# A change to a kernel

A Trainium2 kernel in raw Bass. Each change is traced through the code before it is run; then its result is given, and at the end why.

## The inputs

From the reference program:

~~~python
D_MODEL = 1024
BATCH = 1
SEQ = 128
DEPTH = 2
DEC_BATCH = 1
DEC_SEQ = 512
PAST_LEN = 128
GRID_W = 64
H_A = 6
DA = 32
V_A = 2 * DA
W_B = 256
CONV_W = 3
H_C = 6
NOPE_C = 64
ROPE_C = 32
QK_C = NOPE_C + ROPE_C
V_C = 64
Q_RANK = 192
KV_RANK = 128
IN_COLS = 2 * H_A * 2 * DA + H_A * V_A + 3 * W_B + Q_RANK + KV_RANK + ROPE_C
MIX_W = H_A * V_A + W_B + H_C * V_C
D_FF = 2816
N_EXPERTS = 8
TOP_K = 2
MOE_FF = 1024
N_DENSE = (DEPTH + 1) // 2
N_MOE = DEPTH // 2
ROPE_THETA = 10000.0
Q_BLOCK = 128
EPS = 1e-6
F32 = jnp.float32
kernel_name = 'hybrid_diffattn_shortconv_mla_denoise_step'
~~~

The reference program's inputs, by name, type and shape:

~~~text
x_prompt: float32 [1, 128, 1024]
x_sample: float32 [1, 512, 1024]
cache_diff_k: float32 [1, 2, 128, 6, 2, 32]
cache_diff_v: float32 [1, 2, 128, 6, 64]
cache_mla_ckv: float32 [1, 2, 128, 128]
cache_mla_krope: float32 [1, 2, 128, 32]
c: float32 [1, 1024]
c_ctx: float32 [1024]
w_ada: float32 [2, 1024, 6144]
b_ada: float32 [2, 6144]
norm_mix: float32 [2, 1024]
norm_ffn: float32 [2, 1024]
w_in: float32 [2, 1024, 2272]
qnorm_a: float32 [2, 32]
knorm_a: float32 [2, 32]
lambda_q1: float32 [2, 32]
lambda_k1: float32 [2, 32]
lambda_q2: float32 [2, 32]
lambda_k2: float32 [2, 32]
subln_a: float32 [2, 64]
conv_w: float32 [2, 3, 256]
conv_b: float32 [2, 256]
norm_qa: float32 [2, 192]
w_qb: float32 [2, 192, 576]
norm_kva: float32 [2, 128]
w_kb: float32 [2, 128, 384]
w_vb: float32 [2, 128, 384]
qnorm_c: float32 [2, 96]
knorm_c: float32 [2, 96]
w_out: float32 [2, 1024, 1024]
ffn_w_gate: float32 [1, 1024, 2816]
ffn_w_up: float32 [1, 1024, 2816]
ffn_w_down: float32 [1, 2816, 1024]
router_w: float32 [1, 1024, 8]
moe_w_gate: float32 [1, 8, 1024, 1024]
moe_w_up: float32 [1, 8, 1024, 1024]
moe_w_down: float32 [1, 8, 1024, 1024]
~~~

## The kernel

This version passes the check below. Parts that the changes do not touch are left out, as marked.

~~~python
import math
from contextlib import ExitStack
import numpy as np
import concourse.bass as bass
from concourse import mybir
P = 128
D_MODEL, KC = 1024, 8
CTX, LAT = 128, 512
TOK = CTX + LAT
NT = TOK // P
HALF = TOK // 2
DEPTH = 2
HEADS = 6
DA, VA_W = 32, 64
NOPE, ROPE_W = 64, 32
QK = NOPE + ROPE_W
Q_RANK, KV_RANK = 192, 128
QR = Q_RANK // 2
A_W = HEADS * 2 * DA
W_B = 256
C_W = Q_RANK + KV_RANK + ROPE_W
IN_COLS = 3 * A_W + 3 * W_B + C_W
B_COL = 3 * A_W
C_COL = B_COL + 3 * W_B
D_FF, EXPERTS, MOE_FF = 2816, 8, 1024
GRID_W = 64
EPS = 1e-6
KEYS = 5 * P
KT_TILES = 6
RAW_SLOTS = 4
UNIT = 2048
ADA_COLS = UNIT // KC
ADA_UNITS = 6 * D_MODEL // ADA_COLS
N_ADA = DEPTH * ADA_UNITS
U_CONV, U_QKV, U_LATENT, U_OUT, U_FFN = 0, 3, 11, 12, 16
# ... lines 36 to 39 left out
FFN_UNITS = [DENSE_ROUNDS * ROUND + 2 * TAIL_PAIRS + 4, EXPERTS * ROUND]
LAYER_U = [0, U_FFN + FFN_UNITS[0]]
SMALL_W = HEADS * QK * 2 + 2 * A_W
R_MIX, R_FFN, R_BADA, R_CW, R_CB, R_QA, N_ROWS = 0, 8, 16, 64, 70, 72, 74
# ... lines 44 to 49 stand in the diff
    for v in range(u):
        r = v - LAYER_U[1] if v >= LAYER_U[1] else v
# ... lines 52 to 57 stand in the diff
    def then(self, instruction):
        self.n += 1
        instruction.then_inc(self.sem, 1)
        self.engine.wait_ge(self.sem, self.n + self.offset)
    def begin(self, offset):
        self.start, self.offset = self.n, offset
        return self.n
    def end(self, start, per, trips):
        assert self.n - start == per, (self.n - start, per)
        self.n, self.offset = start + per * trips, 0
def trunk_program(nc, I, O):
    f32, f32r = mybir.dt.float32, mybir.dt.float32r
    ALU, ACT, AX = mybir.AluOpType, mybir.ActivationFunctionType, mybir.AxisListType
    nc_base = (nc.sbuf_base + 31) // 32 * 32
    ctx = ExitStack()
    with ctx:
        def at(name, shape, offset, dt=f32):
            return nc.alloc_sbuf_tensor_at(name, shape, dt, offset=nc_base + offset)
        OFF_X, OFF_RAW, OFF_SPLIT, OFF_H = 0, 20480, 53248, 86016
        OFF_R = OFF_H + 40960
        OFF_QC, OFF_E, OFF_OB = OFF_R + 35328, OFF_R + 46848, OFF_R + 62208
        OFF_U = OFF_R + 67328
        OFF_CN = OFF_U + 3200
        OFF_S = OFF_R + 77568
        xT = at("xT", [P, KC, TOK], OFF_X)
        raw = [at(f"raw{i}", [P, UNIT], OFF_RAW + i * UNIT * 4) for i in range(RAW_SLOTS)]
# ... lines 84 to 90 stand in the diff
        CKT = [at(f"CKT{i}", [P, 2, P], OFF_CT + 3072 * i + 2048, f32r) for i in range(2)]
# ... lines 92 to 106 stand in the diff
        sqn = at("sqn", [P, HEADS * QK], OFF_U)
        CC = at("CC", [P, KV_RANK + ROPE_W], OFF_U + 2560)
# ... lines 109 to 119 stand in the diff
        AT = at("AT", [P, 2, TOK], OFF_R + 66560)
        RW = at("RW", [P, KC * EXPERTS], OFF_R + 71680)
        RWS = at("RWS", [P, 2, KC * EXPERTS], OFF_R + 71936, f32r)
# ... lines 123 to 133 left out
        def small(name, width, dt=f32):
            t = at(name, [P, width], s_off[0], dt)
            s_off[0] += -(-width * 4 // 32) * 32
            return t
        ident, ones = small("ident", P), small("ones", P)
        MOD = small("MOD", DEPTH * 48 * 2)[:, :].rearrange("p (l m v) -> p l m v", l=DEPTH, v=2)
        GS = small("GS", DEPTH * 2 * KC * 2)[:, :].rearrange("p (l n k v) -> p l n k v", l=DEPTH, n=2, v=2)
        VEC = small("VEC", DEPTH * N_ROWS)[:, :].rearrange("p (l r) -> p l r", l=DEPTH)
        ROPE = small("ROPE", 4 * 64)[:, :].rearrange("p (t s d) -> p t s d", t=4, s=2)
        GR = small("GR", DEPTH * G_W)[:, :].rearrange("p (l g) -> p l g", l=DEPTH)
        CSIL = small("CSIL", 2 * KC)[:, :].rearrange("p (v k) -> p k v", v=2)
        LAM, LTMP = small("LAM", DEPTH), small("LTMP", DEPTH * 2)
# ... lines 146 to 164 stand in the diff
        S = {n: ctx.enter_context(nc.semaphore(n)) for n in names}
        raw_ready = [ctx.enter_context(nc.semaphore(f"raw_ready{i}")) for i in range(RAW_SLOTS)]
        set_free = [S["setA_free"], S["setB_free"]]
        block = ctx.enter_context(nc.Block())
# ... lines 169 to 273 left out
        def _(pool):
# ... lines 275 to 313 left out
                nc.gpsimd.tensor_tensor(tail, tail, scratch, ALU.add).then_inc(S["roped"], 1)
            pool.wait_ge(S["setup_done"], 1)
            pool.wait_ge(S["iota_ready"], 8)
            stores = 0
            for l in range(DEPTH):
                for m in range(2 * NT):
                    g, t = m // NT, m % NT
                    buf = QA if g == 0 else KA
                    pool.wait_ge(S["normed"], l * 21 + m + 1)
                    gain_rope(l, buf[:, t, :].rearrange("p (g d) -> p g d", d=DA), t, 2 * HEADS, DA,
                              (G_QA, G_KA)[g], rope_a[:, :].rearrange("p (g d) -> p g d", d=DA), t > 0)
                    if g == 1 and t == 0:
                        pool.wait_ge(S["roped"], l * 21 + NT + 1)
# ... lines 327 to 345 stand in the diff
                stores += 32
                tiles = [(i % 2, i // 2) for i in range(2 * NT)] + [(1, NT)]
                for i, (k, t) in enumerate(tiles):
# ... lines 349 to 354 stand in the diff
                    gain = GR[:, l, G_SUB:G_SUB + VA_W].unsqueeze(1).broadcast_to([P, HEADS, VA_W])
                    nc.gpsimd.tensor_tensor(v, v, gain, ALU.mult).then_inc(S["subln_gained"], 1)
            for t in range(NT):
                pool.wait_ge(S["y_storedA"], t + 1)
                pool.wait_ge(S["y_storedB"], t + 1)
                dst = O["y_prompt"][0] if t == 0 else O["y_sample"][0, (t - 1) * P:t * P]
                pool.dma_start(dst, xn[:, t, :]).then_inc(S["stores"], 16)
                stores += 16
            pool.wait_ge(S["stores"], stores)
# ... lines 364 to 370 left out
        def mixer_act(A, act, l, base, split_hi, squares, nsq, root):
            act.wait_ge(S["unit_used"], base + 1)
            A.copy(UU[:, :, :].rearrange("p c (h n) -> p (c h) n", h=2), PS[:, 0:4, 0:HALF]).then_inc(S["setA_free"], 1)
# ... lines 374 to 376 left out
            act.wait_ge(set_free[0], products_before(base, 0) + 2)
            if l:
# ... lines 379 to 385 stand in the diff
            for g in range(4):
                split_hi(base + U_QKV + 2 * g + 2)
                for t in range(NT):
                    m = g * NT + t
                    if t < NT - 1:
# ... lines 391 to 397 stand in the diff
                        squares(dst, A_W).then_inc(S["nsq_ready"], 1)
                        nsq[0] += 1
# ... lines 400 to 405 left out
            act.wait_ge(S["proj_free"], l * 20 + 20)
            for t in range(NT):
                ssq = SSC[:, 2 * (t % 2):2 * (t % 2) + 2]
                squares(CN[:, t, 0:Q_RANK], Q_RANK, accum=ssq[:, 0:1]).then_inc(S["act"], 1)
                act.wait_ge(S["act"], 3 * (l * NT + t) + 1)
                A.activation(sqn[:, 0:KV_RANK], CN[:, t, Q_RANK:Q_RANK + KV_RANK], ACT.Square,
                             accum_out=ssq[:, 1:2]).then_inc(S["act"], 1)
                act.wait_ge(S["act"], 3 * (l * NT + t) + 2)
                A.activation(ssq[:, 0:1], ssq[:, 0:1], ACT.Identity, bias=eps[:, :], scale=1.0 / Q_RANK)
                A.activation(ssq[:, 1:2], ssq[:, 1:2], ACT.Identity, bias=eps[:, :], scale=1.0 / KV_RANK).then_inc(
                    S["act"], 1)
                act.wait_ge(S["act"], 3 * (l * NT + t) + 3)
# ... lines 418 to 425 stand in the diff
                if t < NT:
                    for j in range(2):
                        A.activation(CQT[t % 2][:, 0, j, :], bank[0:QR, j * P:(j + 1) * P], ACT.Identity,
                                     scale=VEC[0:QR, l, R_QA + j:R_QA + j + 1])
                A.copy(CKT[t % 2][:, 0, :], bank[:, 2 * P:3 * P]).then_inc(S["ct_hi"], 1)
            turned_hi(0)
            for t in range(KT_TILES):
                if t + 1 < KT_TILES:
                    turned_hi(t + 1)
                act.wait_ge(S["lat_ready"], l * KT_TILES + t + 1)
                if t < NT:
                    A.copy(QC[:, t, :, :].rearrange("p h d -> p (h d)").rearrange("p (a n) -> p a n", a=2),
                           PS[:, 2:4, 0:288]).then_inc(S["lat_q"], 1)
# ... lines 439 to 445 stand in the diff
                    nsq[0] += 1
                act.wait_ge(S["lat_k"], l * KT_TILES + t + 1)
                squares(KCn[:, t, :, :], HEADS * QK, HEADS).then_inc(S["nsq_ready"], 1)
                nsq[0] += 1
# ... lines 450 to 509 stand in the diff
            for t in range(NT):
                squares(QA[:, t, :], A_W).then_inc(S["nsq_ready"], 1)
# ... lines 512 to 634 left out
        def mixer_dve(V, dve, ch, l, base, split_lo, sums, finish, refine, nsq):
# ... lines 636 to 657 left out
            def turned_lo(t):
                dve.wait_ge(S["ct_hi"], l * KT_TILES + t + 1)
                bank = PS[:, t % 2, :]
# ... lines 661 to 665 left out
                V.tensor_tensor(CKT[t % 2][:, 1, :], bank[:, 2 * P:3 * P], CKT[t % 2][:, 0, :].bitcast(f32),
                                ALU.subtract).then_inc(S["ct_lo"], 1)
            turned_lo(0)
# ... lines 669 to 677 stand in the diff
                sums(HEADS, QK, (S["normed"], n))
# ... lines 679 to 753 stand in the diff
            V.tensor_tensor(MIX[:, 1, 3:5, :], CONV[:, :, :], MIX[:, 0, 3:5, :].bitcast(f32), ALU.subtract).then_inc(
                S["conv_lo"], 1)
            for t in range(NT + 1):
                if t < NT:
                    sums(HEADS, VA_W, (S["subln_done"], l * NT + t - 1) if t > 1 else (S["normed"], (l + 1) * 21))
                if t:
                    finish(QA[:, t - 1, :].rearrange("p (h e) -> p h e", e=VA_W)).then_inc(S["subln_done"], 1)
# ... lines 761 to 831 left out
        def _(dve):
# ... lines 833 to 859 left out
            V.tensor_reduce(LTMP[:, :].rearrange("p (l i) -> p l i", l=DEPTH), LB[:, :, 0:4:2, :], op=ALU.add,
                            axis=AX.X).then_inc(S["lam_summed"], 1)
# ... lines 862 to 865 left out
            dve.wait_ge(S["lam_exp"], 1)
            for l in range(DEPTH):
                l_init = 0.8 - 0.6 * math.exp(-0.3 * l)
                ch.then(V.tensor_tensor(LAM[:, l:l + 1], LTMP[:, 2 * l + 1:2 * l + 2], LTMP[:, 2 * l:2 * l + 1],
                                        ALU.subtract))
# ... lines 871 to 880 stand in the diff
                    ins = V.tensor_tensor(GS[:, l, norm, :, :], GS[:, l, norm, :, :], g, ALU.mult)
                    if l == 1 and norm == 1:
                        ins.then_inc(S["mod_ready"], 1)
                    else:
                        ch.then(ins)
            dve.wait_ge(S["mod_ready"], 1)
# ... lines 887 to 903 left out
                V.tensor_scalar(s_, s_, 1.0 / d, EPS, ALU.mult, ALU.add).then_inc(S["nsq_used"], 1)
# ... lines 905 to 988 left out
        def mixer_pe(T, pe, l, base, turn, product):
# ... lines 990 to 1014 left out
            def turn_c(t):
# ... lines 1016 to 1025 left out
                turn(PS[:, t % 2, 2 * P:3 * P], kv).then_inc(S["ct_turned"], 1)
            pe.wait_ge(S["split_lo"], base + U_LATENT + 1)
            qw = HEADS * QK
            passes = ((0, 0), (1, 0), (0, 1))
            turn_c(0)
            for t in range(KT_TILES):
                if t + 1 < KT_TILES:
                    turn_c(t + 1)
# ... lines 1034 to 1040 stand in the diff
                            for a, w in passes:
                                T.matmul(PS[:, 2 + hf, 0:288], CQT[t % 2][:, a, j, :],
                                         WL[0:QR, w, j * qw + hf * 288:j * qw + (hf + 1) * 288],
                                         start=(j == 0 and a == 0 and w == 0), stop=(j == 1 and w == 1))
                for i in range(2):
                    for a, w in passes:
                        ins = T.matmul(PS[:, 4 + i, 0:A_W], CKT[t % 2][:, a, :],
                                       WL[:, w, 2 * qw + i * A_W:2 * qw + (i + 1) * A_W],
                                       start=(a == 0 and w == 0), stop=(w == 1))
# ... lines 1050 to 1132 stand in the diff
                if i == 0:
                    pe.wait_ge(S["subln_gained"], l * NT + t + 1)
                if w >= 2:
                    pe.wait_ge(S["mix_lo"], l * 10 + w - 1)
                for c in range(3):
                    src = QA[:, t, c * P:(c + 1) * P] if i == 0 else OC[:, t, c * P:(c + 1) * P]
# ... lines 1139 to 1183 left out
        def _(pe):
            T = nc.tensor
            def turn(out, in_):
                return T.transpose(out, in_, ident[0:in_.shape[0], 0:in_.shape[0]])
# ... lines 1188 to 1208 left out
            pe.wait_ge(S["small_loaded"], 16 * (2 + 6 * DEPTH))
            for l in range(DEPTH):
                turn(PS[:, 2, l * P:(l + 1) * P], VR[:, l, :])
            turn(PS[:, 2, 2 * P:2 * P + 2 * KC], CR[:, :]).then_inc(S["vec_turned"], 1)
            pe.wait_ge(S["silu_c"], 1)
            per = ADA_COLS // P
# ... lines 1215 to 1228 stand in the diff
                for norm in range(2):
                    q = 2 * l + norm
                    for kc in range(KC):
# ... lines 1232 to 1269 left out
def kernel(**inputs):
# ... lines 1271 to 1273 left out
    arrays, I, O = {}, {}, {}
# ... lines 1275 to 1277 left out
        I[name] = nc.dram_tensor("in_" + name, a.shape, mybir.dt.from_np(a.dtype), kind="ExternalInput").ap()
    table = rope_table()
    arrays["in_rope"] = table
    I["rope"] = nc.dram_tensor("in_rope", table.shape, mybir.dt.float32, kind="ExternalInput").ap()
    for name, shape in _OUTPUTS:
        O[name] = nc.dram_tensor("out_" + name, shape, mybir.dt.float32, kind="ExternalOutput").ap()
# ... lines 1284 to 1286 left out
~~~

## The check

Each version is built for the chip and then run in the instruction-level simulator with its race detector on. The run must end, and the outputs must be finite and agree with the reference within bounds. A version can fail by a data race, a semaphore race, a deadlock, NaN or inf, wrong values, a read of memory that it has not written, or a refusal by the build. The simulator fills memory that was never written with NaN and refuses most reads of bytes that still belong to an earlier tile.

## Change 1, to the kernel above

~~~diff
--- before.py
+++ after.py
@@ -44,6 +44,10 @@
 G_QA, G_KA, G_SUB, G_KV, G_QC, G_KC, G_W = 0, 32, 64, 128, 256, 352, 448
 M_SHIFT1, M_SCALE1, M_GATE1, M_SHIFT2, M_SCALE2, M_GATE2 = 0, 8, 16, 24, 32, 40
 NORMS = 31
+ITEMS = 2 * HEADS * NT
+A_ITEMS = HEADS * NT
+SCORES = 3 * HEADS * NT
+TURNS = 9 * HEADS
 TILE_ORDER = [1, 2, 3, 4, 0]
 def products_before(u, parity=None):
     n = 0
@@ -52,6 +56,21 @@
         if (r < U_QKV or r >= U_OUT) and (parity is None or v % 2 == parity):
             n += 1
     return n
+def score_of(j, c):
+    return 2 * j + c if j < A_ITEMS else A_ITEMS + j
+def comps_of(j):
+    return 2 if j < A_ITEMS else 1
+def groups_of(h):
+    return 6 if h < HEADS else 3
+def groups_before(h):
+    return 6 * min(h, HEADS) + 3 * max(h - HEADS, 0)
+def groups_at(k, place):
+    if k < 0 or k % NT > 2 or k // NT + 1 >= 2 * HEADS:
+        return None
+    h = k // NT + 1
+    if groups_of(h) == 6:
+        return h, 2 * (k % NT) + place
+    return (h, k % NT) if place == 0 else None
 class Chain:
     def __init__(self, engine, sem):
         self.engine, self.sem, self.n, self.offset = engine, sem, 0, 0
@@ -84,7 +103,8 @@
         split = [at(f"split{i}", [P, 2, UNIT], OFF_SPLIT + i * UNIT * 8, f32r) for i in range(2)]
         H = at("H", [P, 2, KC, TOK], OFF_H, f32r)
         MIX = at("MIX", [P, 2, KC, TOK], OFF_H, f32r)
-        VC = at("VC", [P, KT_TILES, 2, A_W], OFF_H, f32r)
+        VC = at("VC", [P, KT_TILES, A_W], OFF_H)
+        PT = [at(f"PT{i}", [P, KEYS], OFF_H + 9216 + 2560 * i) for i in range(2)]
         KCn = at("KCn", [P, KT_TILES, HEADS, QK], OFF_H + 18432)
         OFF_CT = OFF_H + 32256
         CQT = [at(f"CQT{i}", [QR, 2, 2, P], OFF_CT + 3072 * i, f32r) for i in range(2)]
@@ -92,15 +112,12 @@
         rope_c = at("rope_c", [P, HEADS, ROPE_W], OFF_CT + 6144)
         QA = at("QA", [P, NT, A_W], OFF_R)
         KA = at("KA", [P, KT_TILES, A_W], OFF_R + 7680)
-        VA = at("VA", [P, KT_TILES, 2, A_W], OFF_R + 16896, f32r)
-        rope_a = at("rope_a", [P, A_W], OFF_R + 16896)
+        VA = at("VA", [P, KT_TILES, A_W], OFF_R + 16896)
+        rope_a = at("rope_a", [P, A_W], OFF_R + 26112)
         QC = at("QC", [P, NT, HEADS, QK], OFF_QC)
         OC = at("OC", [P, NT, HEADS * QK], OFF_QC)[:, :, 0:A_W]
-        VN = at("VN", [P, KT_TILES, A_W], OFF_QC)
         WL = at("WL", [P, 2, SMALL_W], OFF_E, f32r)
-        E = at("E", [P, 2, 2, KEYS], OFF_E)
-        PTH = at("PTH", [P, KEYS], OFF_E + 10240, f32r)
-        PTL = at("PTL", [P, KEYS], OFF_E + 12800, f32r)
+        E = at("E", [P, 3, 2, KEYS], OFF_E)
         CONV = at("CONV", [P, 2, TOK], OFF_OB)
         UU = at("UU", [P, 2, TOK], OFF_U)
         rstdT = at("rstdT", [P, TOK], OFF_U)
@@ -109,11 +126,10 @@
         HM = at("HM", [P, 2, TOK], OFF_U + 5120)
         CN = at("CN", [P, NT, C_W], OFF_CN)
         KS = at("KS", [P, KT_TILES, 2, 4, DA], OFF_U)
-        CS = at("CS", [P, NT + KT_TILES, QK], OFF_U)
         QT = [at(f"QT{s}", [P, 2, TOK], OFF_SPLIT + s * 16384, f32r) for s in range(2)]
         KT = [at(f"KT{s}", [P, 2, KT_TILES * P], OFF_SPLIT + s * 16384 + 5120, f32r) for s in range(2)]
         QS = [at(f"QS{s}", [P, NT, 2, 4, DA], OFF_SPLIT + s * 16384 + 11264) for s in range(2)]
-        LT = [at(f"LT{s}", [QK, 2, (NT + KT_TILES) * P], OFF_SPLIT + s * 16384, f32r) for s in range(2)]
+        LT = [at(f"LT{s}", [QK, (NT + KT_TILES) * P], OFF_SPLIT + s * 16384) for s in range(2)]
         ACTB = at("ACTB", [P, 2, KC, TOK], OFF_R, f32r)
         COMB = at("COMB", [P, EXPERTS, TOK], OFF_R + 40960)
         SG = at("SG", [P, 2, TOK], OFF_R + 61440)
@@ -146,19 +162,18 @@
         SS, SSC = small("SS", 24), small("SSC", 4)
         RT, RTC = small("RT", 24), small("RTC", 4)
         NT_ = small("NT_", 24)
-        NM, SM, RC, CNEG = small("NM", 4), small("SM", 4), small("RC", 4), small("CNEG", 2)
+        NM, SM, RC, CNEG = small("NM", 6), small("SM", 6), small("RC", 6), small("CNEG", 3)
         iota8, eps = small("iota8", 8), small("eps", 1)
         assert nc_base + s_off[0] <= nc.sbuf_usable_end, (nc_base + s_off[0], nc.sbuf_usable_end)
         PS = ctx.enter_context(nc.psum_tensor("PS", [P, 8, 512], f32))
         PSF = PS[:, :, :].rearrange("p b n -> p (b n)")
         names = ("const_ready small_loaded x_loaded x_turned x_stored vec_turned vec_stored silu_c "
-                 "ada_used mod_ready lam_in lam_summed lam_exp setup_done "
+                 "ada_used ada_out mod_ready lam_in lam_summed lam_exp setup_done "
                  "split_hi split_lo unit_used sq_ready sq_used hm_ready h_hi h_lo "
                  "setA_free setB_free proj_ready proj_free "
-                 "nsq_ready nsq_used root_ready x_root eps_ready normed roped v_split cache_loaded stores "
-                 "ct_turned ct_hi ct_lo lat_ready lat_q lat_k v_lo subln_gained "
-                 "stack_hi stack_lo turned turnA turnB scored max_ready exp_ready w_ready pt_ready "
-                 "pt_hi pt_lo o_ready o_stored lstack_q lstack_k lturned lt_hi lt_lo "
+                 "nsq_ready nsq_used root_ready x_root eps_ready normed roped cache_loaded stores "
+                 "ct_turned ct_hi ct_lo lat_ready lat_q lat_k subln_gained "
+                 "stacked turned turn_out scored max_ready exp_ready w_ready pt_ready pt_out o_ready o_stored "
                  "subln_done mix_turned mix_hi mix_lo conv_hi conv_lo act_ready act_hi act_lo "
                  "router_loaded router_hi router_lo logits_ready top_ready top_exp comb_ready comb_turned comb_stored "
                  "y_turned y_storedA y_storedB dve act pool iota_ready").split()
@@ -327,19 +342,9 @@
                         pool.dma_start(O["new_diff_k"][0, l].rearrange("s h c d -> s (h c d)"),
                                        KA[:, 0, :]).then_inc(S["stores"], 16)
                         stores += 16
-                pool.wait_ge(S["roped"], l * 21 + 2 * NT)
-                pool.wait_ge(S["cache_loaded"], (l + 1) * 64)
-                for t in range(KT_TILES):
-                    if t < NT:
-                        pool.wait_ge(S["proj_free"], l * 20 + 2 * NT + t + 1)
-                    if t == 0:
-                        pool.dma_start(O["new_diff_v"][0, l].rearrange("s h e -> s (h e)"),
-                                       VN[:, 0, :]).then_inc(S["stores"], 16)
-                        stores += 16
-                    ch.then(nc.gpsimd.tensor_copy(VA[:, t, 0, :], VN[:, t, :]))
-                    nc.gpsimd.tensor_tensor(VA[:, t, 1, :], VN[:, t, :], VA[:, t, 0, :].bitcast(f32),
-                                            ALU.subtract).then_inc(S["v_split"], 1)
-                pool.wait_ge(S["stores"], stores)
+                pool.wait_ge(S["proj_free"], l * 20 + 2 * NT + 1)
+                pool.dma_start(O["new_diff_v"][0, l].rearrange("s h e -> s (h e)"), VA[:, 0, :]).then_inc(S["stores"], 16)
+                stores += 16
                 pool.wait_ge(S["nsq_used"], l * NORMS + 2 * NT + 1)
                 pool.dma_start(O["new_mla_ckv"][0, l], CN[:, 0, Q_RANK:Q_RANK + KV_RANK]).then_inc(S["stores"], 16)
                 pool.dma_start(O["new_mla_krope"][0, l], CN[:, 0, Q_RANK + KV_RANK:C_W]).then_inc(S["stores"], 16)
@@ -349,6 +354,22 @@
                     pool.wait_ge(S["normed"], l * 21 + 2 * NT + i + 1)
                     gain_rope(l, KCn[:, t, :, :] if k else QC[:, t, :, :], t, HEADS, QK, G_KC if k else G_QC,
                               rope_c[:, :, :], 0 < t < 5)
+                pool.wait_ge(S["roped"], (l + 1) * 21)
+                pool.wait_ge(S["cache_loaded"], (l + 1) * 64)
+                pool.wait_ge(S["unit_used"], LAYER_U[l] + U_LATENT + 1)
+                pool.wait_ge(S["lat_k"], (l + 1) * KT_TILES)
+                pool.wait_ge(S["stores"], stores)
+                for h in range(HEADS):
+                    if h:
+                        pool.wait_ge(S["turned"], l * TURNS + 6 * h)
+                    for buf, stack, hi, lo in ((QA, QS[h % 2], (0, 2), (1, 3)), (KA, KS, (0, 1), (2, 3))):
+                        src = buf[:, :, h * 2 * DA:(h + 1) * 2 * DA].rearrange("p t (c d) -> p t c d", c=2)
+                        nc.gpsimd.tensor_copy(stack[:, :, :, hi[1], :].bitcast(f32r), src)
+                        ch.then(nc.gpsimd.tensor_copy(stack[:, :, :, hi[0], :].bitcast(f32r), src))
+                        for row in lo:
+                            ins = nc.gpsimd.tensor_tensor(stack[:, :, :, row, :].bitcast(f32r), src, stack[:, :, :, 0, :],
+                                                          ALU.subtract)
+                    ins.then_inc(S["stacked"], 1)
                 for t in range(NT):
                     pool.wait_ge(S["subln_done"], l * NT + t + 1)
                     v = QA[:, t, :].rearrange("p (h e) -> p h e", e=VA_W)
@@ -379,7 +400,7 @@
                 act.wait_ge(S["stores"], l * 64)
             act.dma_start(KA[:, 5, :], I["cache_diff_k"][0, l].rearrange("s h c d -> s (h c d)")).then_inc(
                 S["cache_loaded"], 16)
-            act.dma_start(VN[:, 5, :], I["cache_diff_v"][0, l].rearrange("s h e -> s (h e)")).then_inc(
+            act.dma_start(VA[:, 5, :], I["cache_diff_v"][0, l].rearrange("s h e -> s (h e)")).then_inc(
                 S["cache_loaded"], 16)
             act.dma_start(CC[:, 0:KV_RANK], I["cache_mla_ckv"][0, l]).then_inc(S["cache_loaded"], 16)
             act.dma_start(CC[:, KV_RANK:], I["cache_mla_krope"][0, l]).then_inc(S["cache_loaded"], 16)
@@ -391,7 +412,7 @@
                         act.wait_ge(S["proj_ready"], l * 16 + g * (NT - 1) + t + 1)
                     else:
                         act.wait_ge(S["unit_used"], base + U_QKV + 2 * g + 2)
-                    dst, w = ((QA[:, t, :], A_W), (KA[:, t, :], A_W), (VN[:, t, :], A_W), (CN[:, t, :], C_W))[g]
+                    dst, w = ((QA[:, t, :], A_W), (KA[:, t, :], A_W), (VA[:, t, :], A_W), (CN[:, t, :], C_W))[g]
                     A.copy(dst, PS[:, m % 8, 0:w]).then_inc(S["proj_free"], 1)
                     if g < 2:
                         act.wait_ge(S["proj_free"], l * 20 + m + 1)
@@ -418,8 +439,6 @@
                 A.activation(RTC[:, 2 * (t % 2):2 * (t % 2) + 2], ssq, ACT.Sqrt).then_inc(S["nsq_ready"], 1)
                 nsq[0] += 1
             act.wait_ge(S["unit_used"], base + U_LATENT)
-            act.wait_ge(S["stores"], l * 64 + 32)
-            act.wait_ge(S["v_split"], 6 * (l + 1))
             def turned_hi(t):
                 act.wait_ge(S["ct_turned"], l * KT_TILES + t + 1)
                 bank = PS[:, t % 2, :]
@@ -439,7 +458,7 @@
                 rope = CN[:, t, Q_RANK + KV_RANK:C_W] if t < NT else CC[:, KV_RANK:]
                 A.copy(KCn[:, t, :, NOPE:QK], rope.unsqueeze(1).broadcast_to([P, HEADS, ROPE_W]))
                 A.copy(KCn[:, t, :, 0:NOPE], PS[:, 4, 0:A_W].rearrange("p (h d) -> p h d", h=HEADS))
-                A.copy(VC[:, t, 0, :], PS[:, 5, 0:A_W]).then_inc(S["lat_k"], 1)
+                A.copy(VC[:, t, :], PS[:, 5, 0:A_W]).then_inc(S["lat_k"], 1)
                 if t < NT:
                     act.wait_ge(S["lat_q"], l * NT + t + 1)
                     squares(QC[:, t, :, :], HEADS * QK, HEADS).then_inc(S["nsq_ready"], 1)
@@ -450,60 +469,41 @@
                 if t < NT:
                     root(HEADS, QK)
                 root(HEADS, QK)
-            act.wait_ge(S["roped"], (l + 1) * 21)
-            act.wait_ge(S["cache_loaded"], (l + 1) * 64)
-            act.wait_ge(S["stores"], (l + 1) * 64)
-            def head_items(comps, head, item0, score0):
-                def exps(ti):
-                    par = (head + ti) % 2
-                    cols = KEYS if TILE_ORDER[ti] else P
-                    for c in range(comps):
-                        slot = c if comps == 2 else par
-                        act.wait_ge(S["max_ready"], score0 + comps * ti + c + 1)
-                        out = E[:, par, c, 0:cols]
+            def turn_out(h, g):
+                act.wait_ge(S["turned"], l * TURNS + groups_before(h) + g + 1)
+                s = h % 2
+                if h < HEADS:
+                    dst = (QT[s] if g < 3 else KT[s])[:, :, :].rearrange("p c n -> p (c n)")
+                    first, end = 512 * (g % 3), (2 * TOK if g < 3 else 12 * P)
+                else:
+                    dst, first, end = LT[s], 512 * g, 11 * P
+                n = min(512, end - first)
+                A.copy(dst[:, first:first + n], PS[0:dst.shape[0], 1, 0:n]).then_inc(S["turn_out"], 1)
+            for g in range(6):
+                turn_out(0, g)
+            for k in range(-2, ITEMS):
+                if k + 2 < ITEMS:
+                    j = k + 2
+                    cols = KEYS if TILE_ORDER[j % NT] else P
+                    for c in range(comps_of(j)):
+                        n = score_of(j, c)
+                        bank, m = 2 + 2 * (n % 2), 2 * (j % 3) + c
+                        act.wait_ge(S["max_ready"], l * SCORES + n + 1)
+                        out = E[:, j % 3, c, 0:cols]
                         if cols == KEYS:
-                            src, out = PS[:, 2 + 2 * slot:4 + 2 * slot, 0:HALF], out.rearrange("p (a n) -> p a n", a=2)
+                            src, out = PS[:, bank:bank + 2, 0:HALF], out.rearrange("p (a n) -> p a n", a=2)
                         else:
-                            src = PS[:, 2 + 2 * slot, 0:P]
-                        A.activation(out, src, ACT.Exp, bias=NM[:, 2 * par + c:2 * par + c + 1],
-                                     accum_out=SM[:, 2 * par + c:2 * par + c + 1]).then_inc(S["exp_ready"], 1)
-                exps(0)
-                for ti in range(NT):
-                    if ti + 1 < NT:
-                        exps(ti + 1)
-                    cols = KEYS if TILE_ORDER[ti] else P
-                    act.wait_ge(S["pt_ready"], item0 + ti + 1)
-                    if ti:
-                        act.wait_ge(S["o_ready"], item0 + ti)
-                    A.copy(PTH[:, 0:cols], PSF[:, 3072:3072 + cols]).then_inc(S["pt_hi"], 1)
-            with act.Fori(0, HEADS // 2) as i:
-                for s in range(2):
-                    h = i * 2 + s
-                    item0 = h * NT + l * 60
-                    for buf, stack, rows in ((QA, QS[s], (0, 2)), (KA, KS, (0, 1))):
-                        src = buf[:, :, bass.ds(h * 2 * DA, 2 * DA)].rearrange("p t (c d) -> p t c d", c=2)
-                        for row in rows:
-                            ins = A.copy(stack[:, :, :, row, :].bitcast(f32r), src)
-                    ins.then_inc(S["stack_hi"], 1)
-                    for g in (0, 2, 4):
-                        act.wait_ge(S["turned"], h * 6 + l * 36 + g + 1)
-                        dst = (QT[s] if g < 3 else KT[s])[:, :, :].rearrange("p c n -> p (c n)")
-                        first = 512 * (g % 3)
-                        n = min(512, (2 * TOK if g < 3 else 12 * P) - first)
-                        A.copy(dst[:, first:first + n], PS[:, 0, 0:n]).then_inc(S["turnA"], 1)
-                    head_items(2, s, item0, h * 10 + l * 90)
-            with act.Fori(0, HEADS // 2) as i:
-                for s in range(2):
-                    h = i * 2 + s
-                    item0 = h * NT + l * 60 + 30
-                    act.wait_ge(S["o_ready"], item0)
-                    A.copy(CS[:, 0:NT, :], QC[:, :, bass.ds(h, 1), :].rearrange("p t a d -> p t (a d)")).then_inc(
-                        S["lstack_q"], 1)
-                    for g in range(3):
-                        act.wait_ge(S["lturned"], h * 3 + l * 18 + g + 1)
-                        n = min(512, 11 * P - 512 * g)
-                        A.copy(LT[s][:, 0, 512 * g:512 * g + n], PS[0:QK, g % 2, 0:n]).then_inc(S["lt_hi"], 1)
-                    head_items(1, s, item0, h * NT + l * 90 + 60)
+                            src = PS[:, bank, 0:P]
+                        A.activation(out, src, ACT.Exp, bias=NM[:, m:m + 1], accum_out=SM[:, m:m + 1]).then_inc(
+                            S["exp_ready"], 1)
+                if (hg := groups_at(k, 0)) is not None:
+                    turn_out(*hg)
+                if k >= 0:
+                    cols = KEYS if TILE_ORDER[k % NT] else P
+                    act.wait_ge(S["pt_ready"], l * ITEMS + k + 1)
+                    A.copy(PT[k % 2][:, 0:cols], PSF[:, 3072:3072 + cols]).then_inc(S["pt_out"], 1)
+                if (hg := groups_at(k, 1)) is not None:
+                    turn_out(*hg)
             act.wait_ge(S["o_stored"], (l + 1) * 60)
             split_hi(base + U_OUT)
             A.copy(MIX[:, 0, 3:5, :], CONV[:, :, :]).then_inc(S["conv_hi"], 1)
@@ -669,9 +669,6 @@
             for t in range(KT_TILES):
                 if t + 1 < KT_TILES:
                     turned_lo(t + 1)
-                dve.wait_ge(S["lat_k"], l * KT_TILES + t + 1)
-                V.tensor_tensor(VC[:, t, 1, :], PS[:, 5, 0:A_W], VC[:, t, 0, :].bitcast(f32), ALU.subtract).then_inc(
-                    S["v_lo"], 1)
                 n = l * 21 + 2 * NT + 2 * t
                 if t < NT:
                     sums(HEADS, QK, (S["normed"], n))
@@ -679,75 +676,40 @@
                 if t < NT:
                     finish(QC[:, t, :, :]).then_inc(S["normed"], 1)
                 finish(KCn[:, t, :, :]).then_inc(S["normed"], 1)
-            def head_items(comps, head, item0, score0, store):
-                def maxima(ti):
-                    par = (head + ti) % 2
-                    for c in range(comps):
-                        slot = c if comps == 2 else par
-                        dve.wait_ge(S["scored"], score0 + comps * ti + c + 1)
-                        if TILE_ORDER[ti]:
-                            src, ax = PS[:, 2 + 2 * slot:4 + 2 * slot, 0:HALF], AX.XY
+            for k in range(-2, ITEMS + 1):
+                if k + 2 < ITEMS:
+                    j = k + 2
+                    for c in range(comps_of(j)):
+                        n = score_of(j, c)
+                        bank, m = 2 + 2 * (n % 2), 2 * (j % 3) + c
+                        dve.wait_ge(S["scored"], l * SCORES + n + 1)
+                        if TILE_ORDER[j % NT]:
+                            src, ax = PS[:, bank:bank + 2, 0:HALF], AX.XY
                         else:
-                            src, ax = PS[:, 2 + 2 * slot, 0:P], AX.X
-                        V.tensor_reduce(NM[:, 2 * par + c:2 * par + c + 1], src, op=ALU.max, axis=ax,
-                                        negate=True).then_inc(S["max_ready"], 1)
-                maxima(0)
-                for ti in range(NT):
-                    if ti + 1 < NT:
-                        maxima(ti + 1)
-                    par = (head + ti) % 2
-                    cols = KEYS if TILE_ORDER[ti] else P
-                    dve.wait_ge(S["exp_ready"], score0 + comps * (ti + 1))
-                    ch.then(V.reciprocal(RC[:, 2 * par:2 * par + comps], SM[:, 2 * par:2 * par + comps]))
-                    if comps == 2:
-                        ch.then(V.tensor_scalar(CNEG[:, par:par + 1], RC[:, 2 * par + 1:2 * par + 2],
-                                                SM[:, 2 * par:2 * par + 1], LAM[:, l:l + 1], ALU.mult, ALU.mult))
-                        V.scalar_tensor_tensor(out=E[:, par, 0, 0:cols], in0=E[:, par, 1, 0:cols],
-                                               scalar=CNEG[:, par:par + 1], in1=E[:, par, 0, 0:cols],
+                            src, ax = PS[:, bank, 0:P], AX.X
+                        V.tensor_reduce(NM[:, m:m + 1], src, op=ALU.max, axis=ax, negate=True).then_inc(
+                            S["max_ready"], 1)
+                if 0 <= k + 1 < ITEMS:
+                    j = k + 1
+                    m, cols = 2 * (j % 3), KEYS if TILE_ORDER[j % NT] else P
+                    dve.wait_ge(S["exp_ready"], l * SCORES + score_of(j, comps_of(j) - 1) + 1)
+                    if j >= 3:
+                        dve.wait_ge(S["o_stored"], l * ITEMS + j - 2)
+                    n = comps_of(j)
+                    ch.then(V.reciprocal(RC[:, m:m + n], SM[:, m:m + n]))
+                    if n == 2:
+                        ch.then(V.tensor_scalar(CNEG[:, j % 3:j % 3 + 1], RC[:, m + 1:m + 2], SM[:, m:m + 1],
+                                                LAM[:, l:l + 1], ALU.mult, ALU.mult))
+                        V.scalar_tensor_tensor(out=E[:, j % 3, 0, 0:cols], in0=E[:, j % 3, 1, 0:cols],
+                                               scalar=CNEG[:, j % 3:j % 3 + 1], in1=E[:, j % 3, 0, 0:cols],
                                                op0=ALU.mult, op1=ALU.add).then_inc(S["w_ready"], 1)
-                    dve.wait_ge(S["pt_hi"], item0 + ti + 1)
-                    V.tensor_tensor(PTL[:, 0:cols], PSF[:, 3072:3072 + cols], PTH[:, 0:cols].bitcast(f32),
-                                    ALU.subtract).then_inc(S["pt_lo"], 1)
-                    dve.wait_ge(S["o_ready"], item0 + ti + 1)
-                    V.tensor_scalar(store(TILE_ORDER[ti]), PS[:, par, 0:VA_W],
-                                    RC[:, 2 * par:2 * par + 1], None, ALU.mult).then_inc(S["o_stored"], 1)
-            dve.wait_ge(S["roped"], (l + 1) * 21)
-            dve.wait_ge(S["cache_loaded"], (l + 1) * 64)
-            with dve.Fori(0, HEADS // 2) as i:
-                start = ch.begin(i * 20)
-                for s in range(2):
-                    h = i * 2 + s
-                    dve.wait_ge(S["stack_hi"], h + l * HEADS + 1)
-                    for buf, stack, rows in ((QA, QS[s], (1, 3)), (KA, KS, (2, 3))):
-                        src = buf[:, :, bass.ds(h * 2 * DA, 2 * DA)].rearrange("p t (c d) -> p t c d", c=2)
-                        for row in rows:
-                            ins = V.tensor_tensor(stack[:, :, :, row, :].bitcast(f32r), src, stack[:, :, :, 0, :],
-                                                  ALU.subtract)
-                    ins.then_inc(S["stack_lo"], 1)
-                    for g in (1, 3, 5):
-                        dve.wait_ge(S["turned"], h * 6 + l * 36 + g + 1)
-                        dst = (QT[s] if g < 3 else KT[s])[:, :, :].rearrange("p c n -> p (c n)")
-                        first = 512 * (g % 3)
-                        V.tensor_copy(dst[:, first:first + 512], PS[:, 1, :]).then_inc(S["turnB"], 1)
-                    head_items(2, s, h * NT + l * 60, h * 10 + l * 90,
-                               lambda t, h=h: QA[:, t, bass.ds(h * VA_W, VA_W)])
-                ch.end(start, 20, HEADS // 2)
-            with dve.Fori(0, HEADS // 2) as i:
-                start = ch.begin(i * 10)
-                for s in range(2):
-                    h = i * 2 + s
-                    dve.wait_ge(S["o_ready"], h * NT + l * 60 + 30)
-                    V.tensor_copy(CS[:, NT:, :], KCn[:, :, bass.ds(h, 1), :].rearrange("p t a d -> p t (a d)")).then_inc(
-                        S["lstack_k"], 1)
-                    for g in range(3):
-                        dve.wait_ge(S["lt_hi"], h * 3 + l * 18 + g + 1)
-                        n = min(512, 11 * P - 512 * g)
-                        V.tensor_tensor(LT[s][:, 1, 512 * g:512 * g + n], PS[0:QK, g % 2, 0:n],
-                                        LT[s][:, 0, 512 * g:512 * g + n].bitcast(f32), ALU.subtract).then_inc(
-                            S["lt_lo"], 1)
-                    head_items(1, s, h * NT + l * 60 + 30, h * NT + l * 90 + 60,
-                               lambda t, h=h: OC[:, t, bass.ds(h * VA_W, VA_W)])
-                ch.end(start, 10, HEADS // 2)
+                if k >= 1:
+                    j = k - 1
+                    h, t, m = j // NT, TILE_ORDER[j % NT], 2 * (j % 3)
+                    dst = (QA[:, t, h * VA_W:(h + 1) * VA_W] if h < HEADS else
+                           OC[:, t, (h - HEADS) * VA_W:(h - HEADS + 1) * VA_W])
+                    dve.wait_ge(S["o_ready"], l * ITEMS + j + 1)
+                    V.tensor_scalar(dst, PS[:, 0, 0:VA_W], RC[:, m:m + 1], None, ALU.mult).then_inc(S["o_stored"], 1)
             dve.wait_ge(S["o_stored"], (l + 1) * 60)
             split_lo(base + U_OUT)
             dve.wait_ge(S["conv_hi"], l + 1)
@@ -871,10 +833,14 @@
                 ins = V.tensor_scalar(LAM[:, l:l + 1], LAM[:, l:l + 1], float(-l_init), None, ALU.add)
             ins.then_inc(S["setup_done"], 1)
             for l in range(DEPTH):
-                dve.wait_ge(S["ada_used"], (l + 1) * ADA_UNITS)
-                bias = VEC[:, l, R_BADA:R_BADA + 48].unsqueeze(2).broadcast_to([P, 48, 2])
-                ch.then(V.tensor_tensor(MOD[:, l, :, :], PS[:, 3 + l, 0:96].rearrange("p (m v) -> p m v", v=2),
-                                        bias, ALU.add))
+                with dve.Fori(0, ADA_UNITS // RAW_SLOTS) as i:
+                    for s in range(RAW_SLOTS):
+                        dve.wait_ge(S["ada_used"], l * ADA_UNITS + s + 1 + i * RAW_SLOTS)
+                        m = 2 * (i * RAW_SLOTS + s)
+                        bias = VEC[:, l, bass.ds(R_BADA + m, 2)].unsqueeze(2).broadcast_to([P, 2, 2])
+                        V.tensor_tensor(MOD[:, l, bass.ds(m, 2), :], PS[:, 4 + s, 0:4].rearrange("p (m v) -> p m v", v=2),
+                                        bias, ALU.add).then_inc(S["ada_out"], 1)
+                dve.wait_ge(S["ada_out"], (l + 1) * ADA_UNITS)
                 for norm, m in ((0, M_SCALE1), (1, M_SCALE2)):
                     ch.then(V.tensor_scalar(GS[:, l, norm, :, :], MOD[:, l, m:m + KC, :], 1.0, None, ALU.add))
                     g = VEC[:, l, (R_MIX, R_FFN)[norm]:(R_MIX, R_FFN)[norm] + KC].unsqueeze(2).broadcast_to([P, KC, 2])
@@ -1034,7 +1000,6 @@
                 pe.wait_ge(S["ct_lo"], l * KT_TILES + t + 1)
                 if t:
                     pe.wait_ge(S["lat_k"], l * KT_TILES + t)
-                    pe.wait_ge(S["v_lo"], l * KT_TILES + t)
                 if t < NT:
                     for hf in range(2):
                         for j in range(2):
@@ -1050,83 +1015,71 @@
                 ins.then_inc(S["lat_ready"], 1)
             pe.wait_ge(S["lat_ready"], (l + 1) * KT_TILES)
             pe.sem_inc(S["unit_used"], 1)
-            def head_items(comps, head, item0, score0, scores, V, v_at):
-                def score(ti):
-                    par = (head + ti) % 2
-                    t = TILE_ORDER[ti]
-                    for c in range(comps):
-                        slot = c if comps == 2 else par
-                        if comps * ti + c >= 2:
-                            pe.wait_ge(S["exp_ready"], score0 + comps * ti + c - 1)
-                        for hf in range(2 if t else 1):
-                            ins = scores(c, t, hf, PS[:, 2 + 2 * slot + hf, 0:HALF if t else P])
-                        ins.then_inc(S["scored"], 1)
-                score(0)
-                for ti in range(NT):
-                    if ti + 1 < NT:
-                        score(ti + 1)
-                    par, t = (head + ti) % 2, TILE_ORDER[ti]
-                    if comps == 2:
-                        pe.wait_ge(S["w_ready"], item0 - l * 30 + ti + 1)
+            def turn_group(h, g):
+                n = l * TURNS + groups_before(h) + g
+                if h or g:
+                    pe.wait_ge(S["turn_out"], n)
+                if h < HEADS:
+                    stack, tiles, first = (QS[h % 2], NT, 4 * g) if g < 3 else (KS, KT_TILES, 4 * (g - 3))
+                    blocks = [stack[:, j % tiles, j // tiles, :, :].rearrange("p a d -> p (a d)")
+                              for j in range(first, min(first + 4, 2 * tiles))]
+                else:
+                    blocks = [QC[:, j, h - HEADS, :] if j < NT else KCn[:, j - NT, h - HEADS, :]
+                              for j in range(4 * g, min(4 * g + 4, NT + KT_TILES))]
+                for i, block in enumerate(blocks):
+                    ins = turn(PS[0:block.shape[1], 1, i * P:(i + 1) * P], block)
+                ins.then_inc(S["turned"], 1)
+            def score(j, c):
+                h, t, n = j // NT, TILE_ORDER[j % NT], score_of(j, c)
+                s = h % 2
+                if n >= 2:
+                    pe.wait_ge(S["exp_ready"], l * SCORES + n - 1)
+                if j % NT == 0 and c == 0:
+                    pe.wait_ge(S["turn_out"], l * TURNS + groups_before(h + 1))
+                width = HALF if t else P
+                for hf in range(2 if t else 1):
+                    first = P + hf * HALF if t else 0
+                    if h < HEADS:
+                        q, k_ = QT[s][:, c, t * P:(t + 1) * P], KT[s][:, c, first:first + width]
                     else:
-                        pe.wait_ge(S["exp_ready"], score0 + ti + 1)
-                    n = 5 if t else 1
-                    for j in range(n):
-                        ins = turn(PSF[:, 3072 + j * P:3072 + (j + 1) * P], E[:, par, 0, j * P:(j + 1) * P])
+                        q, k_ = LT[s][:, t * P:(t + 1) * P], LT[s][:, TOK + first:TOK + first + width]
+                    ins = T.matmul(PS[:, 2 + 2 * (n % 2) + hf, 0:width], q, k_, start=True, stop=True)
+                ins.then_inc(S["scored"], 1)
+            pe.wait_ge(S["lat_k"], (l + 1) * KT_TILES)
+            pe.wait_ge(S["roped"], (l + 1) * 21)
+            pe.wait_ge(S["stacked"], l * HEADS + 1)
+            for g in range(6):
+                turn_group(0, g)
+            for k in range(-2, ITEMS + 1):
+                if k + 2 < ITEMS:
+                    for c in range(comps_of(k + 2)):
+                        score(k + 2, c)
+                if (hg := groups_at(k, 0)) is not None:
+                    if hg[0] < HEADS and hg[1] == 0:
+                        pe.wait_ge(S["stacked"], l * HEADS + hg[0] + 1)
+                    turn_group(*hg)
+                if k >= 1:
+                    j = k - 1
+                    h, t = j // NT, TILE_ORDER[j % NT]
+                    pe.wait_ge(S["pt_out"], l * ITEMS + j + 1)
+                    if j:
+                        pe.wait_ge(S["o_stored"], l * ITEMS + j)
+                    tiles = range(1, 6) if t else range(1)
+                    V, col = (VA, h * VA_W) if h < HEADS else (VC, (h - HEADS) * VA_W)
+                    for i, kt in enumerate(tiles):
+                        ins = T.matmul(PS[:, 0, 0:VA_W], PT[j % 2][:, i * P:(i + 1) * P], V[:, kt, col:col + VA_W],
+                                       start=(i == 0), stop=(i == len(tiles) - 1))
+                    ins.then_inc(S["o_ready"], 1)
+                if 0 <= k < ITEMS:
+                    if comps_of(k) == 2:
+                        pe.wait_ge(S["w_ready"], l * A_ITEMS + k + 1)
+                    else:
+                        pe.wait_ge(S["exp_ready"], l * SCORES + score_of(k, 0) + 1)
+                    for i in range(5 if TILE_ORDER[k % NT] else 1):
+                        ins = turn(PSF[:, 3072 + i * P:3072 + (i + 1) * P], E[:, k % 3, 0, i * P:(i + 1) * P])
                     ins.then_inc(S["pt_ready"], 1)
-                    pe.wait_ge(S["pt_lo"], item0 + ti + 1)
-                    if ti >= 2:
-                        pe.wait_ge(S["o_stored"], item0 + ti - 1)
-                    for j in range(n):
-                        tile_ = 1 + j if t else 0
-                        for pt, s_ in ((PTH, 0), (PTH, 1), (PTL, 0)):
-                            ins = T.matmul(PS[:, par, 0:VA_W], pt[:, j * P:(j + 1) * P],
-                                           V[:, tile_, s_, v_at], start=(j == 0 and s_ == 0 and pt is PTH),
-                                           stop=(j == n - 1 and pt is PTL))
-                    ins.then_inc(S["o_ready"], 1)
-                pe.wait_ge(S["o_stored"], item0 + NT)
-            pe.wait_ge(S["v_split"], (l + 1) * 6)
-            with pe.Fori(0, HEADS // 2) as i:
-                for s in range(2):
-                    h = i * 2 + s
-                    pe.wait_ge(S["stack_lo"], h + l * HEADS + 1)
-                    for g in range(6):
-                        if g >= 2:
-                            pe.wait_ge(S[("turnA", "turnB")[g % 2]], h * 3 + l * 18 + g // 2)
-                        stack, tiles, first = (QS[s], NT, 4 * g) if g < 3 else (KS, KT_TILES, 4 * (g - 3))
-                        for j in range(first, min(first + 4, 2 * tiles)):
-                            ins = turn(PS[:, g % 2, (j - first) * P:(j - first + 1) * P],
-                                       stack[:, j % tiles, j // tiles, :, :].rearrange("p a d -> p (a d)"))
-                        ins.then_inc(S["turned"], 1)
-                    pe.wait_ge(S["turnA"], h * 3 + l * 18 + 3)
-                    pe.wait_ge(S["turnB"], h * 3 + l * 18 + 3)
-                    def scores(c, t, hf, out, s=s):
-                        first = P + hf * HALF if t else 0
-                        return T.matmul(out, QT[s][:, c, t * P:(t + 1) * P],
-                                        KT[s][:, c, first:first + (HALF if t else P)], start=True, stop=True)
-                    head_items(2, s, h * NT + l * 60, h * 10 + l * 90, scores, VA, bass.ds(h * VA_W, VA_W))
-            pe.wait_ge(S["v_lo"], (l + 1) * KT_TILES)
-            with pe.Fori(0, HEADS // 2) as i:
-                for s in range(2):
-                    h = i * 2 + s
-                    pe.wait_ge(S["lstack_q"], h + l * HEADS + 1)
-                    pe.wait_ge(S["lstack_k"], h + l * HEADS + 1)
-                    for g in range(3):
-                        if g == 2:
-                            pe.wait_ge(S["lt_lo"], h * 3 + l * 18 + 1)
-                        for j in range(4 * g, min(4 * g + 4, NT + KT_TILES)):
-                            ins = turn(PS[0:QK, g % 2, (j - 4 * g) * P:(j - 4 * g + 1) * P], CS[:, j, :])
-                        ins.then_inc(S["lturned"], 1)
-                    pe.wait_ge(S["lt_lo"], h * 3 + l * 18 + 3)
-                    def scores(c, t, hf, out, s=s):
-                        first = TOK + (P + hf * HALF if t else 0)
-                        n = HALF if t else P
-                        for a, b in passes:
-                            ins = T.matmul(out, LT[s][:, a, t * P:(t + 1) * P], LT[s][:, b, first:first + n],
-                                           start=(a == 0 and b == 0), stop=(b == 1))
-                        return ins
-                    head_items(1, s, h * NT + l * 60 + 30, h * NT + l * 90 + 60, scores, VC,
-                               bass.ds(h * VA_W, VA_W))
+                if (hg := groups_at(k, 1)) is not None:
+                    turn_group(*hg)
             pe.wait_ge(S["o_stored"], (l + 1) * 60)
             for w in range(2 * NT):
                 t, i = w // 2, w % 2
@@ -1215,14 +1168,14 @@
             for l in range(DEPTH):
                 with pe.Fori(0, ADA_UNITS // RAW_SLOTS) as i:
                     for s in range(RAW_SLOTS):
-                        n = l * ADA_UNITS + s
                         pe.wait_ge(raw_ready[s], 16 * (l * ADA_UNITS // RAW_SLOTS + 1) + i * 16)
+                        if l:
+                            pe.wait_ge(S["ada_out"], l * ADA_UNITS + s - RAW_SLOTS + 1 + i * RAW_SLOTS)
                         W = raw[s][:, :].rearrange("p (k n) -> p k n", k=KC)
                         for c in range(per):
                             for k in range(KC):
-                                ins = T.matmul(PS[:, 3 + l, bass.ds(2 * (s * per + c) + i * (2 * per * RAW_SLOTS), 2)],
-                                               W[:, k, c * P:(c + 1) * P], CSIL[:, k, :], start=(k == 0),
-                                               stop=(k == KC - 1))
+                                ins = T.matmul(PS[:, 4 + s, 2 * c:2 * c + 2], W[:, k, c * P:(c + 1) * P], CSIL[:, k, :],
+                                               start=(k == 0), stop=(k == KC - 1))
                         ins.then_inc(S["ada_used"], 1)
             for l in range(DEPTH):
                 base = LAYER_U[l]
~~~

### Trace

1. Hunks in order.
- Constants and helpers: `ITEMS` = 60, `A_ITEMS` = 30, `SCORES` = 90, `TURNS` = 54; score and group numbering.
- SBUF map: `VC` and `VA` become plain f32, `PT` ring of 2, `E` ring of 3, `rope_a` moves, `VN`, `CS`, `PTH`, `PTL` go, `LT` becomes f32.
- `NM`, `SM`, `RC` grow to 6, `CNEG` to 3; semaphores `ada_out`, `stacked`, `turn_out`, `pt_out` arrive.
- Pool: V split removed, value store reads `VA`; Pool builds the stacks.
- ACT: writes `VA` and `VC`; one item pipeline with `turn_out`, exps, `pt_out`.
- DVE: pipeline of maxima, weights and output store; adaLN bias add per unit from banks 4 to 7.
- PE: pipeline with turns in bank 1, scores in banks 2 to 5, P transposes in banks 6 and 7, output in bank 0; adaLN products into `PS[:, 4 + s, 2 * c:2 * c + 2]`.

2. SBUF sums. `VC` is 6*384*4 = 9216 bytes, then `PT` 2*2560 to 14336, below `KCn` at 18432. `VA` runs 16896 to 26112, `rope_a` to 27648, which is `OFF_QC` relative to `OFF_R` = 35328 only if the offset base is read wrongly: `OFF_QC` is `OFF_R + 46848`-style text, in fact `OFF_QC` comes from the tuple `OFF_R + 35328`. So `rope_a` ends well below it. `E` takes 3*2*2560 = 15360 from 46848 to 62208, exactly `OFF_OB`. `LT` takes 11*128*4 = 5632 bytes. All fit.

3. Store counts. Per layer Pool issues 16 for K, 16 for V and 32 for the latent outputs, 64 in all, matching `act.wait_ge(S["stores"], l * 64)`. The V store waits `proj_free` at l*20+11, the copy of tile 0 of group 2. The count holds.

4. Stacks. Does Pool overwrite `KS` while the PE still turns the head before? For h = 1 it waits `turned` ≥ 6, for h = 5 ≥ 30, which is every group of head h-1. `KS` overlays `sqn`, `CC` and part of `CN`; the waits on `roped`, `lat_k` and `stores` stand before the first stack, so those readers are finished. The subtraction reads row 0, whose copy is awaited through `ch.then`. Closed.

5. Does the turn schedule deadlock? Head 1's six groups go out at k = 0, 1, 2, two each. `score(5, 0)` at k = 3 waits `turn_out` ≥ `groups_before(2)` = 12, which ACT produces by its trip 2. ACT's trip 2 needs `pt_ready` 3, which the PE gives in trip 2 before the second group. For latent heads three groups go out in place 0; the last head is 11, with k = 50 to 52. At k = 55 `groups_at` returns None since 12 is not below 12. The total is 36 + 18 = 54 = `TURNS`. No cycle appears.

6. Rings, middle trip k = 20. ACT writes `E[:, 22 % 3]` = slot 1, last used by item 19. Its trip 19 waited `pt_ready` ≥ 20, so item 19's transposes are done. DVE writes `NM` of item 22 after having waited for the exps of item 20, later than item 19's. `RC` of item j waits `o_stored` ≥ j-2, meaning item j-3 is stored. `SM` slot reuse by ACT follows `max_ready` of item 22, issued by DVE after its awaited reads of item 19's sums. Closed.

7. `PT` and PSUM. ACT writes `PT[k % 2]` after `pt_ready` k+1; on the PE that transpose follows the output matmuls of item k-1, and the Trainium skill's TensorE page states that matmuls complete in program order, so item k-2's reads are over. Banks 6 and 7 are rewritten for item k after `pt_out` ≥ k. Bank 0 waits `o_stored`. Score banks wait `exp_ready` ≥ n-1, which covers score n-2 in that pair. Bank 1 waits `turn_out`. The last trip, k = 60, stores item 59. Closed.

8. adaLN. `ADA_COLS` = 256, `ADA_UNITS` = 24, six trips of four slots. Unit u uses bank 4 + u%4. In the earlier version each unit had its own columns of bank 3 + l, so nothing was rewritten within a layer. Now unit 4 (l = 0, i = 1, s = 0) writes bank 4, columns 0:4, that unit 0 wrote and DVE must read. Which line holds unit 4 until DVE has read unit 0?

9. The PE lines are `pe.wait_ge(raw_ready[s], ...)` and then
`if l: pe.wait_ge(S["ada_out"], l * ADA_UNITS + s - RAW_SLOTS + 1 + i * RAW_SLOTS)`.
The `if` is Python, evaluated when the loop is built: for l = 0 no `ada_out` wait exists in any of the six trips. It spares trip 0, where the count would be -3 to 0, but drops trips 1 to 5 too, where 1 to 20 are needed. For l = 1, i = 0, s = 0 the wait is 24-3 = 21, correct for unit 20.

10. Could `raw_ready` carry the order? Unit 4 needs the second load into `raw[0]`. The loader's lines are left out, but they are unchanged, and `ada_out` is a new name, so they cannot wait on it. The buffer is freed by PE use, `ada_used`, which says nothing about DVE. DVE reads unit 0 only after `ada_used` ≥ 1 and after its lambda chain (`lam_exp`, `setup_done`), none of which the printed PE loop waits for. So DVE's read of bank 4 for unit 0 and the PE's write for unit 4 are unordered, for 20 units of layer 0. The Trainium skill's PSUM page adds that a TensorE write and a VectorE read in one bank and quadrant at once raise a collision.

11. Would it show up otherwise first? Every wait still fills: `ada_used` and `ada_out` reach 48, so nothing hangs. Late DVE reads could also give wrong modulation values, but the unordered pair is what the race detector meets at the start of the run.

12. Forecast. The attention pipeline closes in its rings and counts. The adaLN banks in layer 0 are reused without any wait for the reader, before any attention runs. A data race on PSUM banks 4 to 7 is expected.

Verdict before the run: it fails with a data race (chance of passing: 7 in 100).

### Result

The version failed with a data race.

~~~text
PsumBankConflict: PSUM bank conflict (core 0): PE WRITE(PS) and the earlier DVE READ(PS) both use PSUM bank 4, partitions 0-31, and nothing orders them: the earlier instruction is DVE instruction #25 and engine PE is only synchronized with DVE instructions through #12.
Prior Instruction I-3127 : DVE TensorTensor out=[dt.float32@MOD_109_set:R[DVE_tmp_3140][[192, 128], [1, 4]]] in=[dt.float32@PS_set+2048:[[4096, 128], [1, 4]], dt.float32@VEC_111_set:R[DVE_tmp_3134][[148, 128], [1, 2], [0, 2]]] op=AluOpType.add  update:S[ada_out]++1
Current Instruction I-6544 :  PE Matmult wait:S[raw_ready0]>=R[PE_tmp_6541] out=[dt.float32@PS_set+2048:[[4096, 128], [1, 2]]] in=[dt.float32@CSIL_114_set:[[16, 128], [8, 2]], dt.float32@raw0_50_set:[[2048, 128], [1, 128]]] start_tensor_calc=True stop_tensor_calc=False tile_size=(128, 128) tile_position=(0, 0) 
~~~

## Trying a fix

Steps 8 to 10 found this fault. The message shows it at bank 4: DVE instruction #25 reads `PS_set+2048` and updates `ada_out`, while the PE matmul waits only on `raw_ready0` and knows DVE through #12. The Python `if l:` drops every layer 0 wait. A repair must hold each reuse of a bank, without a negative count in trip 0.

~~~diff
--- before.py
+++ after.py
@@ -1170,6 +1170,4 @@
                     for s in range(RAW_SLOTS):
                         pe.wait_ge(raw_ready[s], 16 * (l * ADA_UNITS // RAW_SLOTS + 1) + i * 16)
-                        if l:
-                            pe.wait_ge(S["ada_out"], l * ADA_UNITS + s - RAW_SLOTS + 1 + i * RAW_SLOTS)
                         W = raw[s][:, :].rearrange("p (k n) -> p k n", k=KC)
                         for c in range(per):
@@ -1178,4 +1176,5 @@
                                                start=(k == 0), stop=(k == KC - 1))
                         ins.then_inc(S["ada_used"], 1)
+                    pe.wait_ge(S["ada_out"], l * ADA_UNITS + RAW_SLOTS + i * RAW_SLOTS)
             for l in range(DEPTH):
                 base = LAYER_U[l]
~~~

Each trip now ends after DVE has read its four banks: counts 4 to 24 in layer 0 and 28 to 48 in layer 1, all positive and all reachable. The final wait also orders the last reads before later PE work. The new risk is a cycle if DVE's left-out setup lines need PE work placed after this loop, which is unlikely. The attention pipeline has not been shown to run yet and could hide a second fault, though its printed counts close. Chance of passing: 80 in 100.

The patched version passed the check.

The pass confirms the order on PSUM banks 4 to 7 in the simulator; the patched version was not run on a chip. The patch cures the fault but adds more order than needed: unit 4 now waits for DVE's read of unit 3 too, and layer 1 loses its per-slot waits. "without a negative count" is stricter than shown: no run tested one. The forecast guessed at DVE's left-out setup lines.

## Why change 1 failed

The rule is that a write to a PSUM bank that another engine reads must be ordered, directly or through other waits, after every earlier read of that bank in the same quadrant; `raw_ready` and `ada_used` do not count DVE's reads. Before the change each unit had its own columns of bank 3 + l, and DVE read them once, after all 24 units of the layer.

The chip is exposed too: the Trainium skill's PSUM page states that a TensorE write and a VectorE read in one bank and quadrant at once raise `PSUM_COLLISION`, and a late read could take the next unit's product (not run).

The trace in hindsight. Step 9 decided it, with the right cause, and its counts hold.
Step 2 has a false phrase, "`OFF_QC` is `OFF_R + 46848`-style text": 46848 is the offset of `OFF_E`, and `OFF_QC` is `OFF_R + 35328`, as its next words say. `rope_a` ends at 27648, so the check stands.
Step 10 rested partly on left-out loader lines, that `raw_ready` cannot wait on `ada_out`; the message settles this for the reported pair, since `raw_ready0` did not order it.
The patched version, which leaves the attention code alone, supports the closed attention steps 4 to 7 under the simulator only.

To carry over. When a change moves another engine's read of a PSUM bank in among the loop trips that write it, check that every later write to that bank, at other columns too, is ordered after the read; a Python `if` on the outer layer index removes the wait from the whole loop built for a layer where it is false, not only from trip 0.
